# A change to a kernel

A Trainium2 kernel in raw Bass. Each change is traced through the code before it is run; then its result is given, and at the end why.

## The inputs

From the reference program:

~~~python
D_MODEL = 1024
BATCH = 1
SEQ = 512
DEPTH = 2
HEAD_DIM = 64
N_HEADS_A = D_MODEL // HEAD_DIM // 2
N_GROUPS_B = D_MODEL // HEAD_DIM // 2
WIDTH_A = N_HEADS_A * HEAD_DIM
WIDTH_B = N_GROUPS_B * HEAD_DIM
MIX_WIDTH = WIDTH_A + WIDTH_B
MIX_IN_WIDTH = 3 * WIDTH_A + 2 * WIDTH_B
DILATED_PATTERNS = ((128, 1), (512, 4), (2048, 16))
SGU_CHUNK = 128
RWKV_HEADS = D_MODEL // HEAD_DIM
D_DECAY_LORA = 64
D_AAA_LORA = 64
D_MV_LORA = 32
D_GATE_LORA = 160
RWKV_GN_EPS = 64e-5
N_EXPERTS = 16
N_EXPERT_GROUPS = 4
EXPERTS_PER_GROUP = N_EXPERTS // N_EXPERT_GROUPS
TOP_K = 2
D_EXPERT = 256
N_EVEN = (DEPTH + 1) // 2
N_ODD = DEPTH // 2
RMS_EPS = 1e-6
kernel_name = 'hybrid_dilated_sgu_rwkv7_grouped_moe'
~~~

The reference program's inputs, by name, type and shape:

~~~text
x: float32 [1, 512, 1024]
c: float32 [1, 1024]
ada_w: float32 [2, 2, 1024, 3072]
ada_b: float32 [2, 2, 3072]
mix_w_in: float32 [1, 1024, 2560]
mix_w_out: float32 [1, 1024, 1024]
sgu_norm_g: float32 [1, 512]
sgu_w: float32 [1, 8, 128, 128]
sgu_b: float32 [1, 8, 128]
rwkv_mu: float32 [1, 6, 1024]
rwkv_w_rkv: float32 [1, 3, 1024, 1024]
rwkv_w_o: float32 [1, 1024, 1024]
rwkv_w0: float32 [1, 1024]
rwkv_w1: float32 [1, 1024, 64]
rwkv_w2: float32 [1, 64, 1024]
rwkv_a0: float32 [1, 1024]
rwkv_a1: float32 [1, 1024, 64]
rwkv_a2: float32 [1, 64, 1024]
rwkv_v0: float32 [0, 1024]
rwkv_v1: float32 [0, 1024, 32]
rwkv_v2: float32 [0, 32, 1024]
rwkv_g1: float32 [1, 1024, 160]
rwkv_g2: float32 [1, 160, 1024]
rwkv_k_k: float32 [1, 1024]
rwkv_k_a: float32 [1, 1024]
rwkv_r_k: float32 [1, 16, 64]
rwkv_ln_w: float32 [1, 1024]
rwkv_ln_b: float32 [1, 1024]
router_w: float32 [1024, 16]
router_b: float32 [16]
moe_w1: float32 [2, 16, 1024, 256]
moe_w3: float32 [2, 16, 1024, 256]
moe_w2: float32 [2, 16, 256, 1024]
final_norm_g: float32 [1024]
~~~

## The kernel

This version passes the check below. Parts that the changes do not touch are left out, as marked.

~~~python
from contextlib import ExitStack
import concourse.bass as bass
from concourse import mybir
from concourse.alu_op_type import AluOpType as ALU
F32 = mybir.dt.float32
I32 = mybir.dt.int32
ACT = mybir.ActivationFunctionType
AX = mybir.AxisListType.X
P = 128
D = 1024
S = 512
NB = S // P
KC = D // P
HD = 64
NHA = 8
WA = NHA * HD
NEXP, NGRP, EPG, DEXP = 16, 4, 4, 256
NADA = 4
SPAN = 128
EPS = 1e-6
GN_EPS = 64e-5
KAPPA = float(2.718281828459045 ** -0.5)
NEG = 1e30
MAX_ITEMS = 24
RING = 6
LONG = 2
def bank_plan():
    plan, count = [], {}
    def add(kind, ring="a"):
        plan.append((kind, count.get(kind, 0), ring))
        count[kind] = count.get(kind, 0) + 1
    def norm():
        for c in range(KC):
            add("xTa" if c % 2 else "xTv")
# ... lines 35 to 78 left out
def rwkv_plan(add):
# ... lines 80 to 93 left out
    for step in scan_steps():
# ... lines 95 to 101 left out
        elif kind == "lower":
            add("lo")
        elif kind == "X":
            add("X")
# ... lines 106 to 110 left out
            add(kind)
    for _ in range(2 * NB):
        add("g")
    for _ in range(KC):
        add("yT")
LEVELS = 6
def scan_steps():
    steps = [("cumulate", 0), ("exponents", 0), ("scale", 0)]
    for c in range(KC + 2):
        walk = []
        if 1 <= c <= KC:
            for j in range(NB):
                walk += [[("R", c - 1, h, j) for h in range(2)],
                         [("U", c - 1, h, j) for h in range(2)],
                         [("Y", c - 1, h, j) for h in range(2)]
                         + [("dS", c - 1, h, j) for h in range(2) if j < NB - 1]]
        norm = [(k, c - 2) for k in ("mean", "square", "variance", "rstd", "output") if c >= 2]
        ahead = [(k, c + 1) for k in ("cumulate", "exponents", "scale") if c + 1 < KC]
        def take(queue, steps=steps):
            if queue:
                steps += queue.pop(0) if queue is walk else [queue.pop(0)]
        if c < KC:
            steps.append(("turn", c))
            for h in range(2):
                for j in range(NB):
                    steps.append(("scores", c, h, j))
                    if j % 2:
                        take(walk)
            for h in range(2):
                steps.append(("lower", c, h))
            take(walk)
            take(norm)
            for lv in range(LEVELS):
                steps += [("X", c, h, lv) for h in range(2)]
                take(norm)
                if lv == LEVELS - 1:
                    take(walk)
                steps += [("T", c, h, lv) for h in range(2)]
                take(walk)
                if lv < LEVELS - 1:
                    steps += [("N", c, h, lv) for h in range(2)]
                    if lv in (0, 2):
                        take(walk)
                take(ahead)
        while walk:
            take(walk)
        while norm:
            take(norm)
    return steps
FILLED_TOGETHER = {
    "xT": ("xTa", "xTv"), "mod": ("vec", "mod"), "mixer_in": ("q", "k", "v", "u", "z"),
    "attention": ("score", "pT", "oT"), "gating": ("swT", "mix", "sT"),
    "rwkv_in": ("wl", "al", "gl", "v1", "r1", "k1", "zw", "za", "nrm"),
    "triangles": ("bkT", "bon", "sc", "lo", "X", "Tn", "Tt"), "walk": ("R", "U", "Y", "dS"), "rwkv_out": ("g", "yT"),
    "route": ("logit", "rank", "list"), "y": ("y",), "gate": ("gate",), "o": ("o",)}
EMPTIED_TOGETHER = {
# ... lines 167 to 171 left out
def shared(plan, families, what, sem):
    sems, value = {}, {}
    for family, kinds in families.items():
        count = 0
        for kind, n, _ in plan:
            if kind in kinds:
                count += 1
                value[kind, n + 1] = count
                sems[kind] = sem(f"{family}_{what}")
    return sems, lambda kind, n: (sems[kind], value[kind, n])
def build(nc, io):
    ctx = ExitStack()
    with ctx:
        def sb(name, shape, dt=F32):
            return ctx.enter_context(nc.sbuf_tensor(name, shape, dt))
        sems = {}
        def sem(name):
            if name not in sems:
                sems[name] = ctx.enter_context(nc.semaphore(name))
            return sems[name]
        arena = sb("arena", [P, 8, 4096])
        def area(i, pattern=None, **kw):
            a = arena[:, i, :]
            return a.rearrange(pattern, **kw) if pattern else a
        X = area(0, "p (b f) -> p b f", b=NB)
        HT = area(1, "p (c t) -> p c t", c=KC)
        XN = area(2, "p (b f) -> p b f", b=NB)
# ... lines 199 to 203 left out
        SW = arena[:, 5, 2048:3072].rearrange("p (g j) -> p g j", g=NHA)
        SWT = arena[:, 5, 3072:4096].rearrange("p (g j) -> p g j", g=NHA)
        Pb = arena[:, 2, 0:1536].rearrange("p (n s) -> p n s", n=3)
        PT = arena[:, 2, 1536:3072].rearrange("p (n s) -> p n s", n=3)
        OB = arena[:, 2, 3072:4096].rearrange("p (n s) -> p n s", n=2)
# ... lines 209 to 211 left out
        WR = sb("WR", [P, 2, KC, 512])
        W2 = sb("W2", [P, 2, 2, D])
        LO = sb("LO", [P, 2304])
        TWA2 = sb("TWA2", [P, 2 * S])
        TWA = TWA2[:, 0:S]
        TG = sb("TG", [P, 2, S])
        ident = sb("ident", [P, P])
# ... lines 219 to 221 left out
        w2flat = W2[:, :, :, :].rearrange("p a b c -> p (a b c)")
        MA = w2flat[:, 0:512]
        MU = w2flat[:, 512:1024]
        DI = w2flat[:, 1024:1536].bitcast(I32)
        VA = LO[:, 0:P]
        VB = LO[:, P:2 * P]
# ... lines 228 to 230 left out
        MOD = sb("MOD", [P, NADA, 24])
        GB = sb("GB", [P, D])
        DG = TG[:, :, :].rearrange("p a (b c) -> p (a b) c", c=P)
# ... lines 234 to 247 left out
        SLI = sb("SLI", [P, 2, NB], I32)
        CN = sb("CN", [1, 32], I32)
        LI = sb("LI", [P, 32], I32)
        IDX = sb("IDX", [P, 1], I32)
# ... lines 252 to 259 left out
        CB = arena[:, 6:8, :].rearrange("p a n -> p (a n)").rearrange("p (k f) -> p k f", k=8)
        xn_dram = nc.dram_tensor("xn_rows", (S, D), F32, kind="Internal").ap()
        y_dram = nc.dram_tensor("expert_rows", (MAX_ITEMS * P, D), F32, kind="Internal").ap()
        PS = ctx.enter_context(nc.psum_tensor("PS", [P, 8, 512], F32))
        SG = LO[:, 0:64]
        CH = LO[:, 832:896].rearrange("p (b e) -> p b e", b=NB)
        HOTI = LO[:, 896:1096].rearrange("p (k i) -> p k i", k=8)
        HOTR = LO[:, 1280:2304].rearrange("p (k r) -> p k r", k=8)
        SLF = sb("SLF", [P, 8])
        RI = sb("RI", [P, 2, 8], I32)
        RF = sb("RF", [P, 2, 8])
        def masks(v, link):
            ts, stt = nc.vector.tensor_scalar, nc.vector.scalar_tensor_tensor
            low = tmp[:, 0, :].bitcast(I32)
            v.wait_ge(sem("dist"), 1)
            link(ts(low, DI[:, :], 3, None, ALU.bitwise_and))
            link(ts(MU[:, :], low, 0.0, None, ALU.is_equal))
            link(ts(low, DI[:, :], 15, None, ALU.bitwise_and))
            link(stt(MU[:, :], low, 0.0, MU[:, :], ALU.is_equal, ALU.add))
            link(stt(MU[:, :], DI[:, :], float(SPAN), MU[:, :], ALU.is_le, ALU.add))
            link(stt(MU[:, :], DI[:, :], 0.0, MU[:, :], ALU.is_ge, ALU.mult))
            link(ts(MA[:, :], MU[:, :], 0.0, NEG, ALU.is_equal, ALU.mult))
        def route(v, link, layer, M):
            tt, ts, stt, red = (nc.vector.tensor_tensor, nc.vector.tensor_scalar, nc.vector.scalar_tensor_tensor,
                                nc.vector.tensor_reduce)
            G = NB * NGRP
            sel = LO[:, 64:128]
            A, B = LO[:, 128:384], LO[:, 384:640]
            rank, m1, m2 = LO[:, 640:704], LO[:, 704:768], LO[:, 768:832]
            at = [1096]
            def small(n):
                at[0] += n
                return LO[:, at[0] - n:at[0]]
# ... lines 293 to 297 left out
            def ranks(out, src, n):
                a4 = A[:, 0:16 * n].rearrange("p (g j i) -> p g j i", j=4, i=4)
                b4 = B[:, 0:16 * n].rearrange("p (g j i) -> p g j i", j=4, i=4)
                other = e3(src).unsqueeze(2).to_broadcast([P, n, 4, 4])
                own = e3(src).unsqueeze(3).to_broadcast([P, n, 4, 4])
                link(tt(a4, other, own, ALU.is_gt))
                link(tt(b4, other, own, ALU.is_equal))
                low = ltm[:, :, :].rearrange("p j i -> p (j i)").unsqueeze(1).to_broadcast([P, n, 16])
                link(tt(B[:, 0:16 * n].rearrange("p (g k) -> p g k", k=16),
                        B[:, 0:16 * n].rearrange("p (g k) -> p g k", k=16), low, ALU.mult))
                link(tt(A[:, 0:16 * n], A[:, 0:16 * n], B[:, 0:16 * n], ALU.add))
                link(red(out, A[:, 0:16 * n].rearrange("p (m i) -> p m i", i=4), AX, ALU.add))
# ... lines 310 to 371 left out
        XX = area(2, "p (c t) -> p c t", c=KC)
        XM = [area(3, "p (c t) -> p c t", c=KC), area(4, "p (c t) -> p c t", c=KC)]
        V1 = area(5, "p (b f) -> p b f", b=NB)
        R1 = area(6, "p (c t) -> p c t", c=KC)
        K1 = area(7, "p (c t) -> p c t", c=KC)
        SGW, AA, KK = XM[0], XM[1], XX
        AR = HT
        RN = [GB[:, 0:512], GB[:, 512:1024]]
        W1L = LO[:, 0:512].rearrange("p (c f) -> p c f", c=KC)
        A1L = LO[:, 512:1024].rearrange("p (c f) -> p c f", c=KC)
        G1L = LO[:, 1024:2304].rearrange("p (c f) -> p c f", c=KC)
        WA2 = w2flat[:, 0:1024]
        G2A = w2flat[:, 1024:2048]
        G2B = w2flat[0:32, 2048:3072]
        LNW = w2flat[:, 0:1024]
        LNB = TWA2[:, :]
        MK = w2flat[:, 3072:3584].bitcast(I32)
        t1 = arena[:, 1, :].rearrange("p (n j t) -> p n j t", n=8, j=NB)
        Tn = [t1[:, h] for h in range(2)]
        XT = [t1[:, 2 + h] for h in range(2)]
        Tt = [[t1[:, 4 + 2 * par + h] for h in range(2)] for par in range(2)]
        LT = [GB[:, h * 512:h * 512 + 512].rearrange("p (j t) -> p j t", j=NB) for h in range(2)]
        LM = [LO[:, h * 512:h * 512 + 512].rearrange("p (j t) -> p j t", j=NB) for h in range(2)]
        CU = LO[:, 1024:1536]
        E1 = LO[:, 1536:2048]
        wrf = WR[:, :, :, :].rearrange("p a b c -> p (a b c)")
        PM = [[wrf[:, (2 * par + h) * 1536:(2 * par + h + 1) * 1536].rearrange("p (j m t) -> p j m t", j=NB, m=3)
               for h in range(2)] for par in range(2)]
        BK = [wrf[:, 6144 + par * 1024:6144 + (par + 1) * 1024].rearrange("p (j m f) -> p j m f", j=NB, m=2)
              for par in range(2)]
        LV = sb("LV", [P, P])
        pairs = tmp[:, 1, 256:384]
        joins = tmp[:, 1, 384:512]
        NM = w2flat[:, 3584:4096]
        MID = sb("MID", [P, NB])
        EM = sb("EM", [P, NB])
        EE = sb("EE", [P, NB])
        DD = sb("DD", [P, 3, NB])
        BON = tmp[:, 1, 192:256].rearrange("p (c n) -> p c n", c=KC)
        RH = LO[:, 2048:2176].rearrange("p (h d) -> p h d", h=2)
        UU = LO[:, 2176:2304].rearrange("p (h d) -> p h d", h=2)
        ST = tmp[:, 1, 0:128].rearrange("p (h d) -> p h d", h=2)
        SD = tmp[:, 1, 128:192]
# ... lines 415 to 427 left out
        def bank(kind, n):
            return PS[:, drained_at[kind, n][0], :]
        def open_bank(pe, kind, n):
            b, before = drained_at[kind, n]
            if before:
                pe.wait_ge(*free(before[0], before[1] + 1))
            return PS[:, b, :]
        block = ctx.enter_context(nc.Block())
        tiles = [(io["mix_w_in"][0], n * 512) for n in range(5)] + [(io["mix_w_out"][0], n * 512) for n in range(2)]
# ... lines 437 to 444 left out
        def tile_ready(eng, n):
            eng.wait_ge(sem(f"tile_in{n % 2}"), 16 * (n // 2 + 1))
        def moe_sem(layer, name):
            return sem(f"m{layer}_{name}")
        @block.sync
        def _(sp):
# ... lines 451 to 466 left out
            def ada(L, m):
                n = L * 3 * KC + m
                if n >= 4:
                    sp.wait_ge(sem("ada_step"), n - 3)
                sp.dma_start(aring[:, n % 4, :],
                             io["ada_w"][L // 2, L % 2, (m % KC) * P:(m % KC + 1) * P,
                                         (m // KC) * D:(m // KC + 1) * D]
                             ).then_inc(sem(f"ada_in{n % 4}"), 16)
            def tile(n):
                if n >= 2:
                    k, at = tile_last[n - 2]
                    sp.wait_ge(*full(k, at + 1))
                w, col = tiles[n]
                sp.dma_start(WR[:, n % 2, :, :], w[:, col:col + 512].rearrange("(c p) f -> p c f", p=P)
                             ).then_inc(sem(f"tile_in{n % 2}"), 16)
# ... lines 482 to 500 left out
            def moe(layer):
                M = lambda name: moe_sem(layer, name)
# ... lines 503 to 507 left out
                def load(i, e, slot):
                    w = lambda name: io[name][layer][bass.ds(e, 1)]
                    sp.dma_start(WR[:, slot, :, 0:DEXP], w("moe_w1").rearrange("e (c p) f -> p (e c) f", p=P)
                                 ).then_inc(M("w1_in"), 16)
                    sp.dma_start(WR[:, slot, :, DEXP:2 * DEXP], w("moe_w3").rearrange("e (c p) f -> p (e c) f", p=P)
                                 ).then_inc(M("w3_in"), 16)
                    sp.dma_start(W2[:, slot, :, :], w("moe_w2").rearrange("e (c p) f -> p (e c) f", p=P)
                                 ).then_inc(M("w2_in"), 16)
                def earlier(count):
                    sp.wait_ge(M("w1_in"), count)
                    sp.wait_ge(M("w3_in"), count)
                    sp.wait_ge(M("w2_in"), count)
# ... lines 520 to 552 left out
                sp.wait_ge(moe_sem(0, f"w{k + 1}_in"), n * 16)
            sp.wait_ge(moe_sem(0, f"pair_in{NB - 1}"), 32)
            tile(7)
            tile(8)
            sp.dma_start(WA2[0:HD, :], io["rwkv_w2"][0]).then_inc(sem("wa2_in"), 16)
            sp.dma_start(WA2[HD:P, :], io["rwkv_a2"][0]).then_inc(sem("wa2_in"), 16)
            sp.dma_start(G2A, io["rwkv_g2"][0, 0:P, :]).then_inc(sem("g2_in"), 16)
            sp.dma_start(G2B, io["rwkv_g2"][0, P:P + 32, :]).then_inc(sem("g2_in"), 16)
            for n in range(9, 13):
                tile(n)
            sp.wait_ge(*full("za", KC))
            sp.dma_start(LNW, io["rwkv_ln_w"][0].partition_broadcast(P)).then_inc(sem("ln_in"), 16)
            sp.dma_start(LNB, io["rwkv_ln_b"][0].partition_broadcast(P)).then_inc(sem("ln_in"), 16)
            sp.wait_ge(*full("Y", 8 * KC))
            tile(13)
            tile(14)
            moe(1)
            sp.wait_ge(sem("x_done"), 32)
            sp.dma_start(LNW, io["final_norm_g"].partition_broadcast(P)).then_inc(sem("fin_in"), 16)
            for b in range(NB):
# ... lines 573 to 576 left out
        def _(gp):
            done = [0]
            def link(ins):
                done[0] += 1
                ins.then_inc(sem("pool_chain"), 1)
                gp.wait_ge(sem("pool_chain"), done[0])
# ... lines 583 to 588 left out
            gp.iota(io128[:, :], pattern=[[1, P]], base=0, channel_multiplier=0,
                    allow_small_or_imprecise_dtypes=True).then_inc(sem("moe_consts"), 1)
            gp.iota(tid[:, :], pattern=[[P, NB]], base=0, channel_multiplier=1,
                    allow_small_or_imprecise_dtypes=True).then_inc(sem("moe_consts"), 1)
            link(gp.memset(ltm[:, :, :], 1.0))
            gp.affine_select(out=ltm[:, :, :], in_=ltm[:, :, :], compare_op=ALU.is_gt, fill=0.0, base=0,
# ... lines 595 to 598 left out
            def level(gp, c, h, lv):
                n = 2 * (LEVELS - 1) * c + 2 * lv + h
                if c or lv:
                    gp.wait_ge(*full("X", 2 * LEVELS * c + 2 * lv + h - 1 - (2 if lv == 0 else 0)))
                if h == 0:
                    if n:
                        gp.wait_ge(sem("lm_ready"), n)
                    link(gp.tensor_scalar(joins[:, :], LV[:, :], float(lv + 2), None, ALU.is_equal))
                gp.tensor_tensor(LM[h], LT[h], joins[:, :].unsqueeze(1).to_broadcast([P, NB, P]), ALU.mult
                                 ).then_inc(sem("lm_ready"), 1)
            def rms(n, src, dst, needs, width):
                gp.wait_ge(sem("ms_ready"), n + 1)
                gp.tensor_tensor(dst, src, mhalf[:, 0:width], ALU.pow).then_inc(sem("rstd_ready"), 1)
# ... lines 612 to 617 left out
            def moe(layer):
                M = lambda name: moe_sem(layer, name)
# ... lines 620 to 659 left out
            rms(3, ms[:, :], rstd[:, :], None, NB)
            link(gp.memset(blk[:, :], 0.0))
            link(gp.memset(blk[0:HD, 0:HD], 1.0))
            gp.memset(blk[HD:P, HD:P], 1.0).then_inc(sem("blk_ready"), 1)
            gp.wait_ge(sem("blk_ready"), 1)
            link(gp.memset(NM[:, :], 1.0))
            gp.memset(NM[:, 0:S:P], 0.0).then_inc(sem("blk_ready"), 1)
            gp.wait_ge(sem("levels"), 1)
            link(gp.tensor_scalar(pairs[:, :], LV[:, :], 1.0, None, ALU.is_equal))
            gp.wait_ge(*full("k1", 8))
            gp.wait_ge(sem("knorm"), KC)
            gp.memset(wrf[:, 0:6144], 0.0).then_inc(sem("zeroed"), 1)
            gp.wait_ge(sem("kk_unit"), KC)
            gp.memset(GB[:, :], 0.0).then_inc(sem("zeroed"), 1)
            gp.wait_ge(sem("added_key"), 1)
            for c in range(1, KC):
                gp.tensor_tensor(AA[:, c, :], AR[:, c, :], KK[:, c, :], ALU.mult).then_inc(sem("added_key"), 1)
            gp.wait_ge(sem("added_key"), KC)
            for step in scan_steps():
# ... lines 679 to 709 left out
        def _(act):
            def squares(n):
                if n == 0:
                    act.wait_ge(sem("x_in"), 16)
                else:
                    act.wait_ge(sem("x_done"), 8 * n)
                for b in range(NB):
                    nc.scalar.activation(XN[:, b, :], X[:, b, :], ACT.Square, accum_out=ss[:, b:b + 1]
                                         ).then_inc(sem("ss_ready"), 1)
            def hT(n, L):
                for c in range(1, KC, 2):
                    k = 4 * n + c // 2
                    act.wait_ge(*full("xTa", k + 1))
                    if c == 1:
                        act.wait_ge(sem("mod_ready"), L + 2)
                    nc.scalar.activation(HT[:, c, :], bank("xTa", k), ACT.Identity, bias=MOD[:, L, c:c + 1],
                                         scale=MOD[:, L, 8 + c:9 + c]).then_inc(drained["xTa"], 1)
            def gate(k):
                if k:
                    act.wait_ge(sem("x_done"), 8 * k)
                for half in range(2):
                    act.wait_ge(*full("gate", 2 * k + half + 1))
                    nc.scalar.copy(GB[:, half * 512:half * 512 + 512], bank("gate", 2 * k + half)
                                   ).then_inc(drained["gate"], 1)
# ... lines 734 to 736 left out
            for c in range(1, KC, 2):
                act.wait_ge(*full("xTa", c // 2 + 1))
                nc.scalar.copy(HT[:, c, :], bank("xTa", c // 2)).then_inc(drained["xTa"], 1)
            act.wait_ge(sem("mod_ready"), 1)
            act.wait_ge(*free("xTa", 4))
# ... lines 742 to 744 left out
            for f in range(4):
                act.wait_ge(*full("k", f + 1))
                nc.scalar.copy(kT[:, f, :], bank("k", f)).then_inc(drained["k"], 1)
            for b in range(NB):
                act.wait_ge(*full("u", b + 1))
# ... lines 750 to 785 left out
            def moe(layer):
                M = lambda name: moe_sem(layer, name)
                L = 2 * layer + 1
# ... lines 789 to 796 left out
                def turned(wait):
                    act.wait_ge(M("tx"), wait)
                    for c in range(4):
                        last = nc.scalar.activation(XgT[:, c, :], PS[:, 0, c * P:(c + 1) * P], ACT.Identity,
                                                    bias=MOD[:, L, c:c + 1], scale=MOD[:, L, 8 + c:9 + c])
                    last.then_inc(M("xga"), 1)
# ... lines 803 to 814 left out
            moe(0)
            def copy(dst, kind, k, src, func=ACT.Copy):
                act.wait_ge(*full(kind, k + 1))
                nc.scalar.activation(dst, src, func).then_inc(drained[kind], 1)
            def rwkv():
# ... lines 820 to 831 left out
                def norm(c):
                    act.wait_ge(*free("nrm", c + 1))
                    nc.scalar.activation(RN[c % 2], RN[c % 2], ACT.Sqrt).then_inc(sem("knorm"), 1)
# ... lines 835 to 852 left out
                for step in scan_steps():
                    kind = step[0]
                    if kind == "exponents":
                        c = step[1]
                        act.wait_ge(sem("cc"), c + 1)
                        nc.scalar.activation(E1, CU, ACT.Exp, scale=-KAPPA).then_inc(sem("e1"), 1)
                        nc.scalar.activation(EM[:, :], MID[:, :], ACT.Exp, scale=-KAPPA)
                        nc.scalar.activation(EE[:, :], CU[:, P - 1:S:P], ACT.Exp, scale=-KAPPA).then_inc(sem("ee"), 1)
                        act.wait_ge(sem("ce"), c + 1)
                        nc.scalar.activation(SGW[:, c, :], SGW[:, c, :], ACT.Exp, scale=-KAPPA).then_inc(sem("e2"), 1)
                        act.wait_ge(sem("ee"), c + 1)
                        nc.scalar.activation(CU, CU, ACT.Exp, scale=KAPPA).then_inc(sem("e3"), 1)
                    elif kind == "turn":
                        c = step[1]
                        for g in range(2):
                            if c >= 2:
                                act.wait_ge(*full("dS", 6 * (c - 1)))
                            copy(BK[c % 2][:, 2 * g:2 * g + 2, :, :], "bkT", 2 * c + g,
                                 bank("bkT", 2 * c + g).rearrange("p (j m f) -> p j m f", j=2, m=2))
                    elif kind == "lower":
                        _, c, h = step
                        copy(Tn[h], "lo", 2 * c + h, bank("lo", 2 * c + h).rearrange("p (j t) -> p j t", j=NB))
                    elif kind == "X":
                        _, c, h, lv = step
                        n = n_sc["X"]
                        n_sc["X"] += 1
                        if n >= 2:
                            act.wait_ge(*full("Tt", n - 1))
                        if lv < LEVELS - 1:
                            copy(XT[h], "X", n, bank("X", n).rearrange("p (j t) -> p j t", j=NB))
                        else:
                            copy(XT[h][HD:P, :, 0:HD], "X", n,
                                 bank("X", n)[HD:P, 0:NB * HD].rearrange("p (j t) -> p j t", j=NB))
                    elif kind == "N":
# ... lines 887 to 903 left out
                    elif kind == "Y":
                        _, c, h, j = step
                        n = n_sc["Y"]
                        n_sc["Y"] += 1
                        act.wait_ge(sem("prep_done"), c + 1)
                        copy(SGW[:, c, j * P + h * HD:j * P + (h + 1) * HD], "Y", n, bank("Y", n)[:, 0:HD])
                    elif kind == "square":
# ... lines 911 to 920 left out
        def _(v):
            done = [0]
            def link(ins):
                done[0] += 1
                ins.then_inc(sem("dve_chain"), 1)
                v.wait_ge(sem("dve_chain"), done[0])
# ... lines 927 to 943 left out
            def mod(k):
                L, cols = (0, (slice(0, 16), slice(16, 24))[k]) if k < 2 else (k - 1, slice(0, 24))
                v.wait_ge(*full("mod", k + 1))
                tt(MOD[:, L, cols], bank("mod", k)[:, cols], vecA[:, 24 * L + cols.start:24 * L + cols.stop], ALU.add
                   ).then_inc(drained["mod"], 1)
                v.wait_ge(*free("mod", k + 1))
                if k != 1:
                    ts(MOD[:, L, 8:16], MOD[:, L, 8:16], 1.0, None, ALU.add).then_inc(sem("mod_ready"), 1)
                else:
                    nc.vector.engine_nop().then_inc(sem("mod_ready"), 1)
            def rms(n, sums, count, width):
                v.wait_ge(sums, count)
                ts(ms[:, :], ss[:, :], 1.0 / width, EPS, ALU.mult, ALU.add).then_inc(sem("ms_ready"), 1)
                v.wait_ge(sem("rstd_ready"), n + 1)
            def normed(n):
                for b in range(NB):
                    ts(XN[:, b, :], X[:, b, :], rstd[:, b:b + 1], None, ALU.mult).then_inc(sem("xn"), 1)
            def hT(n, L):
                for c in range(0, KC, 2):
                    k = 4 * n + c // 2
                    v.wait_ge(*full("xTv", k + 1))
                    if c == 0:
                        v.wait_ge(sem("mod_ready"), L + 2)
                    ts(HT[:, c, :], bank("xTv", k), MOD[:, L, 8 + c:9 + c], MOD[:, L, c:c + 1], ALU.mult, ALU.add
                       ).then_inc(drained["xTv"], 1)
            def diag(k, L):
                if k:
                    v.wait_ge(*full("gate", 2 * k))
                for c in range(KC):
                    ts(DG[:, c, :], ident[:, :], MOD[:, L, 16 + c:17 + c], None, ALU.mult
                       ).then_inc(sem("diag"), 1)
            def residual(layer):
                v.wait_ge(*free("gate", 2 * (2 * layer + 1)))
                for n in range(8):
                    half, b = n // 4, n % 4
                    k = 8 * layer + n
                    v.wait_ge(*full("y", k + 1))
                    cols = slice(half * 512, half * 512 + 512)
                    tt(tmp[:, n % 2, :], bank("y", k), GB[:, cols], ALU.mult).then_inc(drained["y"], 1)
                    v.wait_ge(*free("y", k + 1))
                    tt(X[:, b, cols], X[:, b, cols], tmp[:, n % 2, :], ALU.add).then_inc(sem("x_done"), 1)
# ... lines 985 to 1004 left out
            def some_ada(n):
                for _ in range(n):
                    ada(*todo.pop(0))
# ... lines 1008 to 1075 left out
            def moe(layer):
                M = lambda name: moe_sem(layer, name)
                L = 2 * layer + 1
# ... lines 1079 to 1084 left out
                def turned(wait):
                    v.wait_ge(M("tx"), wait)
                    for c in range(4, 8):
                        last = ts(XgT[:, c, :], PS[:, 1, (c - 4) * P:(c - 3) * P], MOD[:, L, 8 + c:9 + c],
                                  MOD[:, L, c:c + 1], ALU.mult, ALU.add)
                    last.then_inc(M("xgv"), 1)
# ... lines 1091 to 1116 left out
            def rwkv():
# ... lines 1118 to 1150 left out
                for c in range(KC + 1):
                    if c < KC:
                        v.wait_ge(*full("k1", c + 1))
                        nc.vector.tensor_copy(K1[:, c, :], bank("k1", c)).then_inc(drained["k1"], 1)
                        v.wait_ge(*free("k1", c + 1))
                        ts(KK[:, c, :], K1[:, c, :], vecB[:, 64 + c:65 + c], None, ALU.mult).then_inc(sem("kkr"), 1)
                    if c:
                        m = c - 1
# ... lines 1159 to 1170 left out
                v.wait_ge(sem("kk_unit"), KC)
                tt(AA[:, 0, :], AR[:, 0, :], KK[:, 0, :], ALU.mult).then_inc(sem("added_key"), 1)
                num = {k: 0 for k in ("sc", "Tn", "Tt", "R", "dS")}
                def nxt(kind):
                    num[kind] += 1
                    return num[kind] - 1
                b4 = lambda a: a.rearrange("p (j t) -> p j t", j=NB)
                for step in scan_steps():
                    kind = step[0]
                    if kind == "cumulate":
# ... lines 1181 to 1187 left out
                        if c:
                            v.wait_ge(sem("prep_done"), c)
                        link(nc.vector.tensor_tensor_scan(CU, NM[:, :], SGW[:, c, :], 0.0, ALU.mult, ALU.add))
                        link(nc.vector.tensor_copy(MID[:, :], CU[:, HD - 1:S:P]))
                        tt(b4(CU), b4(CU), MID[:, :].unsqueeze(2).to_broadcast([P, NB, P]), ALU.subtract
                           ).then_inc(sem("cc"), 1)
                        v.wait_ge(sem("cc"), c + 1)
                        tt(SGW[:, c, :], CU, SGW[:, c, :], ALU.subtract).then_inc(sem("ce"), 1)
                    elif kind == "scale":
                        c = step[1]
                        v.wait_ge(sem("added_key"), c + 1)
                        v.wait_ge(sem("ee"), c + 1)
                        v.wait_ge(sem("e1"), c + 1)
                        link(tt(DD[:, c % 3, 0:NB - 1], EE[:, 0:NB - 1], EM[:, 1:NB], ALU.mult))
                        tt(R1[:, c, :], R1[:, c, :], E1, ALU.mult)
                        v.wait_ge(sem("e2"), c + 1)
                        stt(KK[:, c, :], KK[:, c, :], -1.0, SGW[:, c, :], ALU.mult, ALU.mult)
                        v.wait_ge(sem("e3"), c + 1)
                        tt(AA[:, c, :], AA[:, c, :], CU, ALU.mult)
                        tt(K1[:, c, :], K1[:, c, :], CU, ALU.mult).then_inc(sem("prep_done"), 1)
                    elif kind == "turn":
                        c = step[1]
                        v.wait_ge(*full("bon", c + 1))
                        nc.vector.tensor_copy(BON[:, c, :], bank("bon", c)[:, 0:8]).then_inc(drained["bon"], 1)
                        v.wait_ge(*free("bon", c + 1))
                    elif kind == "scores":
                        _, c, h, j = step
                        n = nxt("sc")
                        v.wait_ge(*full("sc", n + 1))
                        if n == 0:
                            v.wait_ge(sem("zeroed"), 2)
                        if c >= 1:
                            v.wait_ge(*full("X", 2 * LEVELS * c))
                            v.wait_ge(sem("lm_ready"), 2 * (LEVELS - 1) * c)
                        ps = bank("sc", n)
                        nc.vector.copy_predicated(LT[h][:, j, :], MK[:, 0:P], ps[:, 0:P]).then_inc(sem("lt_ready"), 1)
                        if c >= 2:
# ... lines 1225 to 1227 left out
                    elif kind == "T":
# ... lines 1229 to 1231 left out
                        if lv == 0:
                            v.wait_ge(sem("tt0"), 2 * c + h + 1)
                        if lv < LEVELS - 1:
                            tt(Tt[c % 2][h], Tt[c % 2][h], b4(bank("Tt", n)), ALU.add).then_inc(drained["Tt"], 1)
                        else:
# ... lines 1237 to 1246 left out
                    elif kind == "dS":
# ... lines 1248 to 1252 left out
                        new = ST[lo, (j + 1) % 2, :]
                        v.wait_ge(sem("prep_done"), c + 1)
                        if j == 0:
                            v.wait_ge(*full("dS", n + 1))
# ... lines 1257 to 1259 left out
                        else:
                            v.wait_ge(*free("dS", n - 1))
                            link(ts(SD[lo, :], ST[lo, j % 2, :], d, None, ALU.mult))
                            v.wait_ge(*full("dS", n + 1))
                            stt(new, ps, d, SD[lo, :], ALU.mult, ALU.add).then_inc(drained["dS"], 1)
                    elif kind == "mean":
                        c = step[1]
# ... lines 1267 to 1283 left out
                    elif kind == "output":
                        c = step[1]
                        y = SGW[:, c, :].rearrange("p (n d) -> p n d", d=HD)
                        v.wait_ge(sem("gn_rstd"), c + 1)
                        tt(y, y, sm[:, 3, :].unsqueeze(2).to_broadcast([P, 8, HD]), ALU.mult).then_inc(sem("gn_y"), 1)
                for k in range(8):
                    half, b = k // 4, k % 4
# ... lines 1291 to 1307 left out
        def _(pe):
            mm = nc.tensor.matmul
            def norm_T(n):
                for c in range(KC):
                    kind = "xTa" if c % 2 else "xTv"
                    k = 4 * n + c // 2
                    out = open_bank(pe, kind, k)
                    if c == 0:
                        pe.wait_ge(sem("xn"), NB * (n + 1))
                    for b in range(NB):
                        last = nc.tensor.transpose(out[:, b * P:(b + 1) * P], XN[:, b, c * P:(c + 1) * P], ident[:, :])
                    last.then_inc(filled[kind], 1)
            def mod(k):
                out = open_bank(pe, "mod", k)
                pe.wait_ge(sem("ada_step"), (2 * KC, 3 * KC)[k] if k < 2 else 3 * KC * k)
                for j in (range(16), range(16, 24))[k] if k < 2 else range(24):
                    last = mm(out[:, j:j + 1], acc[:, j * P:(j + 1) * P], ones[:, 0:1], start=True, stop=True)
                last.then_inc(filled["mod"], 1)
            def gate(k):
                for half in range(2):
                    out = open_bank(pe, "gate", 2 * k + half)
                    pe.wait_ge(sem("diag"), 8 * k + 4 * half + 4)
                    for c in range(4):
                        last = mm(out[:, c * P:(c + 1) * P], ones[:, :], DG[:, 4 * half + c, :], start=True, stop=True)
                    last.then_inc(filled["gate"], 1)
            def rows(kind, k, b, tile, act_T):
                out = open_bank(pe, kind, k)
                for c in range(KC):
                    last = mm(out, act_T[:, c, b * P:(b + 1) * P], WR[:, tile % 2, c, :], start=(c == 0),
                              stop=(c == KC - 1))
                last.then_inc(filled[kind], 1)
            def feats(kind, k, f, tile, act_T):
                out = open_bank(pe, kind, k)
                for c in range(KC):
                    last = mm(out, WR[:, tile % 2, c, f * P:(f + 1) * P], act_T[:, c, :], start=(c == 0),
                              stop=(c == KC - 1))
                last.then_inc(filled[kind], 1)
            def hT_ready(n):
                pe.wait_ge(*free("xTv", 4 * (n + 1)))
                pe.wait_ge(*free("xTa", 4 * (n + 1)))
            def out_proj(layer, first_tile):
                for half in range(2):
                    tile_ready(pe, first_tile + half)
                    for b in range(NB):
                        rows("y", 8 * layer + 4 * half + b, b, first_tile + half, HT)
            pe.wait_ge(sem("ident_ready"), 1)
            pe.wait_ge(sem("vec_in"), 16 * 10)
            for k, r in enumerate((VA, VB)):
                out = open_bank(pe, "vec", k)
                nc.tensor.transpose(out[:, 0:104], r[0:104, :], ident[0:104, 0:104]).then_inc(filled["vec"], 1)
            pe.wait_ge(sem("ones_ready"), 1)
            norm_T(0)
# ... lines 1360 to 1374 left out
            for n in range(NB * NHA + 3):
                if n < NB * NHA:
# ... lines 1377 to 1381 left out
                    mm(out[:, 0:(i + 1) * P], qT[lo:lo + HD, h // 2, i * P:(i + 1) * P],
                       kT[lo:lo + HD, h // 2, 0:(i + 1) * P], start=True, stop=True).then_inc(filled["score"], 1)
                if 2 <= n <= NB * NHA + 1:
                    m = n - 2
# ... lines 1386 to 1434 left out
            def moe(layer):
                M = lambda name: moe_sem(layer, name)
                L = 2 * layer + 1
# ... lines 1438 to 1467 left out
                def turn(wait):
                    pe.wait_ge(M("xg_in"), wait)
                    for c in range(KC):
                        last = nc.tensor.transpose(PS[:, c // 4, (c % 4) * P:(c % 4 + 1) * P],
                                                   Xg[:, c * P:(c + 1) * P], ident[:, :])
                    last.then_inc(M("tx"), 1)
# ... lines 1474 to 1501 left out
            def rwkv():
# ... lines 1503 to 1505 left out
                def small(kind, k, out, w, x, m):
                    for c in range(KC):
                        if k == 0:
                            pe.wait_ge(sem("mixed"), 8 * m + c + 1)
                        last = mm(out, w[:, c, :], x[:, c, :], start=(c == 0), stop=(c == KC - 1))
                    last.then_inc(filled[kind], 1)
# ... lines 1512 to 1530 left out
                for c in range(KC + 1):
                    if c < KC:
# ... lines 1533 to 1535 left out
                        mm(open_bank(pe, "zw", c), WA2[0:HD, c * P:(c + 1) * P], TWA[0:HD, :], start=True, stop=True
                           ).then_inc(filled["zw"], 1)
                        mm(open_bank(pe, "za", c), WA2[HD:P, c * P:(c + 1) * P], TWA[HD:P, :], start=True, stop=True
                           ).then_inc(filled["za"], 1)
                    if c:
                        out = open_bank(pe, "nrm", c - 1)
                        pe.wait_ge(sem("ksq"), c)
                        mm(out, blk[:, :], (CU, E1)[(c - 1) % 2], start=True, stop=True).then_inc(filled["nrm"], 1)
                num = {k: 0 for k in ("sc", "X", "Tn", "Tt", "R", "U", "Y", "dS")}
                def nxt(kind):
                    num[kind] += 1
                    return num[kind] - 1
                for step in scan_steps():
                    kind = step[0]
                    if kind == "turn":
                        c = step[1]
                        pe.wait_ge(sem("prep_done"), c + 1)
                        for g in range(2):
                            out = open_bank(pe, "bkT", 2 * c + g)
                            for q in range(4):
                                j, x = 2 * g + q // 2, (AA, K1)[q % 2]
                                last = nc.tensor.transpose(out[:, q * P:(q + 1) * P], x[:, c, j * P:(j + 1) * P],
                                                           ident[:, :])
                            last.then_inc(filled["bkT"], 1)
                        out = open_bank(pe, "bon", c)
                        pe.wait_ge(sem("rk"), c + 1)
                        for j in range(NB):
                            last = mm(out[:, 2 * j:2 * j + 2], tmp[:, 0, j * P:(j + 1) * P], blk[:, 0:P:HD],
                                      start=True, stop=True)
                        last.then_inc(filled["bon"], 1)
                    elif kind == "scores":
                        _, c, h, j = step
                        n = nxt("sc")
                        lo = slice(h * HD, (h + 1) * HD)
                        at = slice(c * S + j * P, c * S + (j + 1) * P)
                        out = open_bank(pe, "sc", n)
                        for m, left in enumerate((4, 7)):
                            last = mm(out[:, m * 256:(m + 1) * 256].rearrange("p (a t) -> p a t", a=2),
                                      arena[lo, left, at], arena[lo, 2:7:4, at], start=True, stop=True)
                        last.then_inc(filled["sc"], 1)
                    elif kind == "lower":
                        _, c, h = step
                        out = open_bank(pe, "lo", 2 * c + h)
                        pe.wait_ge(sem("tt0"), 2 * c + h + 1)
                        for j in range(NB):
                            last = nc.tensor.transpose(out[:, j * P:(j + 1) * P], Tt[c % 2][h][:, j, :], ident[:, :])
                        last.then_inc(filled["lo"], 1)
                    elif kind == "X":
                        _, c, h, lv = step
                        n = nxt("X")
                        out = open_bank(pe, "X", n)
                        if lv == 0:
                            pe.wait_ge(*free("lo", 2 * c + h + 1))
                        else:
                            pe.wait_ge(*free("Tn", 2 * (LEVELS - 1) * c + 2 * (lv - 1) + h + 1))
                        if lv < LEVELS - 1:
                            pe.wait_ge(sem("lm_ready"), 2 * (LEVELS - 1) * c + 2 * lv + h + 1)
                            for j in range(NB):
                                last = mm(out[:, j * P:(j + 1) * P], LM[h][:, j, :], Tn[h][:, j, :],
# ... lines 1595 to 1600 left out
                    elif kind == "T":
                        _, c, h, lv = step
                        pe.wait_ge(*free("X", 2 * LEVELS * c + 2 * lv + h + 1))
                        if lv:
                            pe.wait_ge(*free("Tt", 2 * LEVELS * c + 2 * (lv - 1) + h + 1))
                        n = nxt("Tt")
                        out = open_bank(pe, "Tt", n)
# ... lines 1608 to 1615 left out
                    elif kind == "N":
                        _, c, h, lv = step
                        n = nxt("Tn")
                        out = open_bank(pe, "Tn", n)
                        pe.wait_ge(*free("Tt", 2 * LEVELS * c + 2 * lv + h + 1))
                        w = P if lv < LEVELS - 2 else HD
                        for j in range(NB):
# ... lines 1623 to 1625 left out
                    elif kind in ("R", "U", "Y", "dS"):
# ... lines 1627 to 1630 left out
                        V = V1[:, j, head]
# ... lines 1632 to 1644 left out
                        elif kind == "U":
                            pe.wait_ge(*free("R", 8 * c + 2 * j + h + 1))
                            pe.wait_ge(*free("Tt", 2 * LEVELS * (c + 1)))
                            mm(out[:, 0:HD], Tt[c % 2][h][:, j, :], RH[:, h, :], start=True, stop=True
                               ).then_inc(filled["U"], 1)
# ... lines 1650 to 1656 left out
                        else:
                            pe.wait_ge(*free("bkT", 2 * (c + 1)))
                            mm(out[lo, 0:HD], BK[c % 2][:, j, 1, lo], V, start=True, stop=False)
                            mm(out[lo, 0:HD], BK[c % 2][:, j, 0, lo], UU[:, h, :], start=False, stop=True
                               ).then_inc(filled["dS"], 1)
                pe.wait_ge(sem("g2_in"), 32)
                for k in range(8):
                    half, b = k // 4, k % 4
# ... lines 1665 to 1667 left out
                    mm(out, TG[:, 0, at], G2A[:, cols], start=True, stop=False)
                    mm(out, TG[0:32, 1, at], G2B[:, cols], start=False, stop=True).then_inc(filled["g"], 1)
                for c in range(KC):
                    out = open_bank(pe, "yT", c)
# ... lines 1672 to 1681 left out
_INS = ['x', 'c', 'ada_w', 'ada_b', 'mix_w_in', 'mix_w_out', 'sgu_norm_g', 'sgu_w', 'sgu_b',
# ... lines 1683 to 1685 left out
def kernel(**inputs):
# ... lines 1687 to 1690 left out
    arrays, io = {}, {}
    for name in _INS:
        a = np.ascontiguousarray(inputs[name])
        arrays[f"in_{name}"] = a
        io[name] = nc.dram_tensor(f"in_{name}", a.shape, mybir.dt.from_np(a.dtype), kind="ExternalInput").ap()
    io["out"] = nc.dram_tensor("out", (1, S, D), F32, kind="ExternalOutput").ap()
# ... lines 1697 to 1700 left out
~~~

## The check

Each version is built for the chip and then run in the instruction-level simulator with its race detector on. The run must end, and the outputs must be finite and agree with the reference within bounds. A version can fail by a data race, a semaphore race, a deadlock, NaN or inf, wrong values, a read of memory that it has not written, or a refusal by the build. The simulator fills memory that was never written with NaN and refuses most reads of bytes that still belong to an earlier tile. The race detector takes semaphore waits and drains, with what follows from them, as order. Queue order serves between TensorE's matmuls and transposes, except in the row-tile case below; on another engine it does not order a compute instruction's write after an earlier compute instruction's read, whatever the distance. It also counts as data races, when nothing orders them, two engines on one PSUM bank and 32-partition quadrant, reads included; two matmuls from different row tiles of one tiling mode into one bank and quadrant; and two Pool instructions in which different Q7 cores both read or both write the same 16 partitions, the cores being counted from each operand's start partition. A wait on an engine's compute instruction covers its earlier compute instructions. Most reads of SBUF or PSUM bytes last written under another tensor's name are refused, padding included.

## Change 1, to the kernel above

~~~diff
--- before.py
+++ after.py
@@ -114,6 +114,7 @@
     for _ in range(KC):
         add("yT")
 LEVELS = 6
+WALKS = ((0, 1, 0, 1, 0, 1, 0, 1, 1), (0, 0, 0, 0, 0, 1), (1, 1, 1, 1, 1, 1), (1, 0, 1, 0, 0))
 def scan_steps():
     steps = [("cumulate", 0), ("exponents", 0), ("scale", 0)]
     for c in range(KC + 2):
@@ -134,22 +135,24 @@
             for h in range(2):
                 for j in range(NB):
                     steps.append(("scores", c, h, j))
-                    if j % 2:
+                    if WALKS[0][4 * h + j]:
                         take(walk)
             for h in range(2):
                 steps.append(("lower", c, h))
-            take(walk)
+            if WALKS[0][8]:
+                take(walk)
             take(norm)
             for lv in range(LEVELS):
                 steps += [("X", c, h, lv) for h in range(2)]
                 take(norm)
-                if lv == LEVELS - 1:
+                if WALKS[1][lv]:
                     take(walk)
                 steps += [("T", c, h, lv) for h in range(2)]
-                take(walk)
+                if WALKS[2][lv]:
+                    take(walk)
                 if lv < LEVELS - 1:
                     steps += [("N", c, h, lv) for h in range(2)]
-                    if lv in (0, 2):
+                    if WALKS[3][lv]:
                         take(walk)
                 take(ahead)
         while walk:
@@ -381,8 +384,9 @@
         A1L = LO[:, 512:1024].rearrange("p (c f) -> p c f", c=KC)
         G1L = LO[:, 1024:2304].rearrange("p (c f) -> p c f", c=KC)
         WA2 = w2flat[:, 0:1024]
-        G2A = w2flat[:, 1024:2048]
-        G2B = w2flat[0:32, 2048:3072]
+        BZ = w2flat[:, 1024:3072].rearrange("p (h m t) -> p h m t", h=2, m=2)
+        G2A = arena[:, 4, 0:1024]
+        G2B = arena[0:32, 4, 1024:2048]
         LNW = w2flat[:, 0:1024]
         LNB = TWA2[:, :]
         MK = w2flat[:, 3072:3584].bitcast(I32)
@@ -556,13 +560,14 @@
             tile(8)
             sp.dma_start(WA2[0:HD, :], io["rwkv_w2"][0]).then_inc(sem("wa2_in"), 16)
             sp.dma_start(WA2[HD:P, :], io["rwkv_a2"][0]).then_inc(sem("wa2_in"), 16)
-            sp.dma_start(G2A, io["rwkv_g2"][0, 0:P, :]).then_inc(sem("g2_in"), 16)
-            sp.dma_start(G2B, io["rwkv_g2"][0, P:P + 32, :]).then_inc(sem("g2_in"), 16)
             for n in range(9, 13):
                 tile(n)
             sp.wait_ge(*full("za", KC))
             sp.dma_start(LNW, io["rwkv_ln_w"][0].partition_broadcast(P)).then_inc(sem("ln_in"), 16)
             sp.dma_start(LNB, io["rwkv_ln_b"][0].partition_broadcast(P)).then_inc(sem("ln_in"), 16)
+            sp.wait_ge(sem("prep_done"), 4)
+            sp.dma_start(G2A, io["rwkv_g2"][0, 0:P, :]).then_inc(sem("g2_in"), 16)
+            sp.dma_start(G2B, io["rwkv_g2"][0, P:P + 32, :]).then_inc(sem("g2_in"), 16)
             sp.wait_ge(*full("Y", 8 * KC))
             tile(13)
             tile(14)
@@ -663,6 +668,7 @@
             gp.memset(blk[HD:P, HD:P], 1.0).then_inc(sem("blk_ready"), 1)
             gp.wait_ge(sem("blk_ready"), 1)
             link(gp.memset(NM[:, :], 1.0))
+            gp.memset(BZ[:, :, :, :], 0.0).then_inc(sem("zeroed"), 1)
             gp.memset(NM[:, 0:S:P], 0.0).then_inc(sem("blk_ready"), 1)
             gp.wait_ge(sem("levels"), 1)
             link(gp.tensor_scalar(pairs[:, :], LV[:, :], 1.0, None, ALU.is_equal))
@@ -1203,8 +1209,13 @@
                         v.wait_ge(sem("e2"), c + 1)
                         stt(KK[:, c, :], KK[:, c, :], -1.0, SGW[:, c, :], ALU.mult, ALU.mult)
                         v.wait_ge(sem("e3"), c + 1)
-                        tt(AA[:, c, :], AA[:, c, :], CU, ALU.mult)
-                        tt(K1[:, c, :], K1[:, c, :], CU, ALU.mult).then_inc(sem("prep_done"), 1)
+                        if c == 0:
+                            v.wait_ge(sem("zeroed"), 1)
+                        for h in range(2):
+                            lo = slice(h * HD, (h + 1) * HD)
+                            last = tt(BZ[lo, h, :, :], arena[lo, 4:8:3, c * S:(c + 1) * S],
+                                      CU[lo, :].unsqueeze(1).to_broadcast([HD, 2, S]), ALU.mult)
+                        last.then_inc(sem("prep_done"), 1)
                     elif kind == "turn":
                         c = step[1]
                         v.wait_ge(*full("bon", c + 1))
@@ -1215,7 +1226,7 @@
                         n = nxt("sc")
                         v.wait_ge(*full("sc", n + 1))
                         if n == 0:
-                            v.wait_ge(sem("zeroed"), 2)
+                            v.wait_ge(sem("zeroed"), 3)
                         if c >= 1:
                             v.wait_ge(*full("X", 2 * LEVELS * c))
                             v.wait_ge(sem("lm_ready"), 2 * (LEVELS - 1) * c)
@@ -1553,9 +1564,11 @@
                         for g in range(2):
                             out = open_bank(pe, "bkT", 2 * c + g)
                             for q in range(4):
-                                j, x = 2 * g + q // 2, (AA, K1)[q % 2]
-                                last = nc.tensor.transpose(out[:, q * P:(q + 1) * P], x[:, c, j * P:(j + 1) * P],
-                                                           ident[:, :])
+                                at = slice((2 * g + q // 2) * P, (2 * g + q // 2 + 1) * P)
+                                for h in range(2):
+                                    lo = slice(h * HD, (h + 1) * HD)
+                                    last = nc.tensor.transpose(out[:, q * P + h * HD:q * P + (h + 1) * HD],
+                                                               BZ[lo, h, q % 2, at], ident[lo, lo])
                             last.then_inc(filled["bkT"], 1)
                         out = open_bank(pe, "bon", c)
                         pe.wait_ge(sem("rk"), c + 1)
@@ -1569,9 +1582,9 @@
                         lo = slice(h * HD, (h + 1) * HD)
                         at = slice(c * S + j * P, c * S + (j + 1) * P)
                         out = open_bank(pe, "sc", n)
-                        for m, left in enumerate((4, 7)):
+                        for m in range(2):
                             last = mm(out[:, m * 256:(m + 1) * 256].rearrange("p (a t) -> p a t", a=2),
-                                      arena[lo, left, at], arena[lo, 2:7:4, at], start=True, stop=True)
+                                      BZ[:, h, m, j * P:(j + 1) * P], arena[:, 2:7:4, at], start=True, stop=True)
                         last.then_inc(filled["sc"], 1)
                     elif kind == "lower":
                         _, c, h = step
~~~

### Trace

1. The hunks, in order.
- `WALKS` replaces the literal conditions around `take(walk)` in `scan_steps`.
- `BZ` takes `w2flat[:, 1024:3072]`, shape [128, 2, 2, 512]. `G2A` and `G2B` move to `arena[:, 4, 0:2048]`.
- Sync: the two `g2_in` DMAs move behind a new `sp.wait_ge(sem("prep_done"), 4)`.
- Pool: a new `memset(BZ)` increments `zeroed`.
- DVE "scale": two `tt` into `BZ[lo, h]` replace the in-place products on `AA` and `K1`; a wait `zeroed >= 1` at c = 0.
- DVE "scores": the `zeroed` wait goes from 2 to 3.
- PE "turn": eight 64-row transposes from `BZ` per "bkT" bank, in place of four 128-row ones.
- PE "scores": lhsT is `BZ[:, h, m, ...]`, rhs is `arena[:, 2:7:4, at]`, on all 128 partitions.

2. `WALKS` against the old conditions. `WALKS[0][4*h+j]` is 1 at indices 1, 3, 5, 7, which is `j % 2`. Index 8 is 1, the unconditional take. `WALKS[1]` is 1 only at lv = 5, `WALKS[2]` always, `WALKS[3]` at lv = 0 and 2. The step list is unchanged, and so is the order of bank kinds.

3. The `zeroed` counts. Pool increments in the order: `BZ` memset (1), `wrf[:, 0:6144]` (2), `GB` (3). All three come from one engine, and a wait on an engine's compute instruction covers its earlier compute instructions. So 1 means `BZ` and 3 means all three. No semaphore race shows here.

4. Pool neighbours of the new memset. It sits between `link(gp.memset(NM[:, :], 1.0))` and `gp.memset(NM[:, 0:S:P], 0.0)`. `NM` is `w2flat[:, 3584:4096]`, `MK` is 3072:3584, `WA2` is 0:1024, and `BZ` is 1024:3072, so the ranges are disjoint. All operands start at partition 0. The earlier readers of these bytes are the `W2` matmuls of `moe(0)`. The memset follows `rms(3, ...)`, which waits `ms_ready >= 4`. The chain from there back to the last `W2` read lies in `moe`, partly left out, so nothing is concluded from it.

5. Who writes `BZ` before the first read? The memset writes all of it under the name `W2`. "scale" then writes `BZ[0:64, 0]` and `BZ[64:128, 1]`, and the other halves stay 0. `arena[lo, 4:8:3, ...]` picks areas 4 (`AA`) and 7 (`K1`), shape [64, 2, 512], matching the output. Both inputs of each `tt` start at the same partition, 0 or 64, so the instruction is legal. In "scores" the zero half cancels the other head's rows of `KK` and `R1`, which "scale" has written on all 128 partitions. The product equals the old one.

6. `BZ` is a single buffer for all c. Does "scale" of c+1 overwrite it under the PE reads of c? `ahead` is taken at the end of each level: cumulate at lv 0, exponents at lv 1, scale at lv 2. Before scale(1), DVE has waited `full("sc", 8)` in the last "scores" step of c = 0. PE issues the "bkT" transposes of c = 0 before those score matmuls, and the wait covers them. For c = 3, scale(4) follows `full("sc", 32)`. For the last, scale(7) follows `full("sc", 56)`. PE reads for c wait on `pe.wait_ge(sem("prep_done"), c + 1)`, incremented by the h = 1 `tt`, which covers the h = 0 one. Both directions are closed by those waits.

7. The moved `G2A` and `G2B`. Columns 0:2048 of area 4 are `AA[:, 0:4, :]`, 512 columns each. Pool writes `AA[:, c]`, and scale(c) waits `added_key >= c + 1` before reading it. `prep_done >= 4` is reached by scale(3), so the DVE reads of c = 0..3 are complete. The printed PE reads of `AA` in "turn" and "scores" are gone. `G2B` covers only partitions 0:32 and is read only there, behind `pe.wait_ge(sem("g2_in"), 32)`. Sync reaches the wait after the `ln_in` DMAs. Scale(3) is taken at lv 2 of c = 2, and no printed line makes it depend on a later sync instruction, so no cycle appears. Other readers of `AA` in `rwkv`, partly left out, cannot be checked.

8. The new transposes, c = 0, g = 0, bank "bkT" 0.
- q = 0, h = 0: input `BZ[0:64, 0, 0, 0:128]`, `ident[0:64, 0:64]`, output `out[:, 0:64]`.
- q = 0, h = 1: input `BZ[64:128, 1, 0, 0:128]`, `ident[64:128, 64:128]`, output `out[:, 64:128]`.
- q = 1: the same pair at columns 128:192 and 192:256, up to q = 3 at 384:448 and 448:512.

The shapes agree: a [64, 128] input gives a [128, 64] output. The values match the old layout, with head h in columns h*64 onward of each block.

9. Which tiles of the array do these use? The Trainium skill, TensorE: Matmul & The Clock Gate, says the row position comes from the partition at which the operands start in SBUF. So h = 0 runs at row 0 and h = 1 at row 64. Both contract over 64 rows and write 128 output partitions, so they share one tiling mode and differ in row tile. The page describes a transpose as a matmul in transpose mode.

10. Do the two writes share a bank and quadrant? Both go to `out = open_bank(pe, "bkT", 2 * c + g)`, one bank, on partitions 0:128, all four quadrants. The columns are disjoint. The Trainium skill, PSUM — Partial Sum Buffer, says different row tiles may not access one bank at the same time and that software must synchronise them; it also says a different address in the bank still collides.

11. Is anything between them? The inner `for h in range(2)` has no `wait_ge` and no drain. The only increment is `last.then_inc(filled["bkT"], 1)` after the eighth transpose. Queue order does not count across row tiles of one tiling mode in one bank and quadrant under the check. The old transposes used all 128 rows, a single tile. The pair at q = 0 of c = 0, g = 0 is therefore unordered, and it recurs in all 16 "bkT" banks.

12. The remaining PE change. The "scores" matmuls now all contract over 128 partitions from partition 0, which removes row tiling there. Each writes 256 columns with `start=True, stop=True`, so nothing accumulates across them. No tensor is allocated, so the SBUF total is unchanged.

13. Weighing. The semaphore counts, the reuse of `BZ` and the move of `G2A`/`G2B` close on printed waits. The one fault found is two TensorE writes from row tiles 0 and 64 into one bank and quadrant with no wait. It is present on every schedule and is met at the first "turn" step, c = 0. The forecast is a data race reported as a PSUM bank conflict on "bkT" 0.

Verdict before the run: it fails with a data race (chance of passing: 7 in 100).

### Result

The version failed with a data race.

~~~text
PsumBankConflict: PSUM bank conflict (core 0): PE WRITE(PS) and the earlier PE WRITE(PS) both use PSUM bank 4, partitions 0-31, and nothing orders them: the earlier instruction is PE instruction #1383 and engine PE is only synchronized with PE instructions through #1382. PSUM collision: two Tensor Engine matmuls from different row tiles (stationary operands at SBUF partitions 0 and 64, tiling mode 64x128) write the same PSUM bank quadrant (partitions 0-127 and 0-127) without ordering. The PE array runs different row tiles of one tiling mode concurrently; on trn2 this is NRT error 1004 (PSUM_COLLISION) at 4 or more fp32 columns per matmul and silently wrong sums at 1-2 columns.
Prior Instruction I-6984 :  PE Matmult wait:S[rwkv_in_dve_drained]>=13 out=[dt.float32@PS_set+2048:[[4096, 128], [1, 64]]] in=[dt.float32@ident_set:[[128, 64], [1, 64]], dt.float32@W2_set+1024:[[4096, 64], [1, 128]]] start_tensor_calc=True stop_tensor_calc=True is_transpose=True tile_size=(64, 128) tile_position=(0, 0) 
Current Instruction I-6985 :  PE Matmult out=[dt.float32@PS_set+2112:[[4096, 128], [1, 64]]] in=[dt.float32@ident_set+8256:[[128, 64], [1, 64]], dt.float32@W2_set+264192:[[4096, 64], [1, 128]]] start_tensor_calc=True stop_tensor_calc=True is_transpose=True tile_size=(64, 128) tile_position=(64, 0) 
~~~

## Trying a fix

Step 11 found this. I-6984 and I-6985 are the q = 0 pair, h = 0 at (0, 0) and h = 1 at (64, 0), both in PSUM bank 4. The repair must keep both writes in one row tile; the zeroed halves of BZ permit 128-row contractions.

~~~diff
--- before.py
+++ after.py
@@ -1568,6 +1568,6 @@
                                 for h in range(2):
                                     lo = slice(h * HD, (h + 1) * HD)
-                                    last = nc.tensor.transpose(out[:, q * P + h * HD:q * P + (h + 1) * HD],
-                                                               BZ[lo, h, q % 2, at], ident[lo, lo])
+                                    last = mm(out[:, q * P + h * HD:q * P + (h + 1) * HD], BZ[:, h, q % 2, at],
+                                              ident[:, lo], start=True, stop=True)
                             last.then_inc(filled["bkT"], 1)
                         out = open_bank(pe, "bon", c)
~~~

Each matmul contracts all 128 partitions against 64 identity columns, so no row tile remains in a bkT bank; it yields the same [128, 64] block in the same columns. The prep_done wait follows the DVE wait on zeroed, so the zero halves are written before PE reads them. No count or allocation changes. The remaining risk is a fault hidden behind the first one, likely a left-out reader of AA under the moved G2A and G2B, or the W2 reuse. Chance of passing: 83 in 100.

The patched version passed the check.

The pass confirms that the collision is gone and that no second fault was hidden behind it in the simulator; the patched version was not run on a chip. The patch cures the fault without an added wait. It gives up the 64-row transposes, while `BZ` and the rest of the change stay. "The repair must keep both writes in one row tile" is too strong: a wait between the tiles, or a bank for each, would also serve. The try named a left-out reader of `AA` and the reuse of `W2` as the likely hidden faults; both rest on left-out lines, and the run reported neither.

## Why change 1 failed

The deciding rule comes from the check and from the Trainium skill, PSUM — Partial Sum Buffer: different row tiles of one tiling mode may not write one bank and quadrant together, even at disjoint columns, and software must separate them. Before the change, transposes over all 128 rows left the order to the TensorE queue, which serves except across row tiles of one tiling mode in one bank and quadrant.

A chip would be harmed: the page reports error 1004 at four or more fp32 columns, and each write here has 64; not run on a chip.

The trace in hindsight. Steps 9 to 11 decided it. One clause of step 7 is false: `AA[:, 0]` is written by DVE, with `tt(AA[:, 0, :], AR[:, 0, :], KK[:, 0, :], ALU.mult)`, and Pool writes only c = 1 to 7; the wait on `added_key` covers both, so the conclusion stands. Step 13 says that the move of `G2A`/`G2B` closes on printed waits, which is more than step 7 had shown. Step 4 names only the `W2` matmuls as earlier readers of these bytes; DVE also reads them in `masks`, as `DI`, which is `w2flat[:, 1024:1536]`. Steps 4 and 7 left open the last `W2` read in `moe` and other readers of `AA`, both in left-out lines. The patched version keeps the `BZ` memset, the single `BZ` buffer of step 6 and the moved `G2A`/`G2B` loads unchanged, so those doubts close for the simulator's check.

To carry over. When a full 128-row matmul or transpose is split into pieces whose operands start at different partitions (0 and 64), check whether those row tiles write the same PSUM bank and quadrant. Disjoint columns and queue order do not separate them; a bank per row tile or a wait does, and so does contracting over all 128 rows again where the other half is zero.
